# A change to a kernel

A Trainium2 kernel in Tile for eight cores. Each change is traced through the code before it is run; then its result is given, and at the end why.

## The inputs

From the reference program:

~~~python
D_MODEL = 1024
BATCH = 1
SEQ = 1024
DEPTH = 1
HEAD_DIM = 64
N_Q_HEADS = 8
N_KV_HEADS = 2
ATTN_WIDTH = N_Q_HEADS * HEAD_DIM
KV_WIDTH = N_KV_HEADS * HEAD_DIM
CONV_WIDTH = D_MODEL - ATTN_WIDTH
MIX_WIDTH = ATTN_WIDTH + CONV_WIDTH
CONV_KERNEL = 31
WINDOW = 128
BLOCK = 128
ROPE_THETA = 10000.0
EPS = 1e-6
IN_WIDTH = ATTN_WIDTH + 2 * KV_WIDTH + ATTN_WIDTH + 2 * CONV_WIDTH + CONV_WIDTH
kernel_name = "hybrid_swa_sink_conformer_adaln"
_drawn_inputs = setup_float32
def setup_float32(seed: int = 0) -> dict:
    key = jax.random.key(0)
    ks = jax.random.split(key, 16)
    f32 = jnp.float32
    n = lambda k, shape, s: jax.random.normal(k, shape, f32) * s
    return {
        "x": n(ks[0], (BATCH, SEQ, D_MODEL), 1.0),
        "c": n(ks[1], (BATCH, D_MODEL), 1.0),
        "w_ada": n(ks[2], (DEPTH, D_MODEL, 3 * D_MODEL), 0.5 * D_MODEL ** -0.5),
        "b_ada": n(ks[3], (DEPTH, 3 * D_MODEL), 0.02),
        "norm_w": 1.0 + n(ks[4], (DEPTH, D_MODEL), 0.02),
        "w_in": n(ks[5], (DEPTH, D_MODEL, IN_WIDTH), D_MODEL ** -0.5),
        "q_norm_w": 1.0 + n(ks[6], (DEPTH, HEAD_DIM), 0.02),
        "k_norm_w": 1.0 + n(ks[7], (DEPTH, HEAD_DIM), 0.02),
        "sinks": n(ks[8], (DEPTH, N_Q_HEADS), 0.5),
        "conv_w": n(ks[9], (DEPTH, CONV_KERNEL, CONV_WIDTH), CONV_KERNEL ** -0.5),
        "conv_b": n(ks[10], (DEPTH, CONV_WIDTH), 0.02),
        "ln_w": 1.0 + n(ks[11], (DEPTH, CONV_WIDTH), 0.02),
        "ln_b": n(ks[12], (DEPTH, CONV_WIDTH), 0.02),
        "w_out": n(ks[13], (DEPTH, MIX_WIDTH, D_MODEL), MIX_WIDTH ** -0.5),
    }
def setup_float32(seed=0):
    import zlib
    import numpy as np
    out = dict(_drawn_inputs(seed))
    spreads = {}
    factors = {'b_ada': 7.04,
     'norm_w': 8.0,
     'q_norm_w': 8.0,
     'k_norm_w': 8.0,
     'sinks': 64.0,
     'conv_b': 26.486,
     'ln_w': 39.335,
     'ln_b': 40.595}
    for name, (base, spread) in spreads.items():
        noise = np.random.default_rng([zlib.crc32(name.encode()), seed]).standard_normal(out[name].shape)
        drawn = base * np.exp(spread * noise) if base else spread * noise
        out[name] = __import__('jax').numpy.asarray(drawn.astype(out[name].dtype))
    for name, factor in factors.items():
        out[name] = (out[name] * factor).astype(out[name].dtype)
    return out
def setup_inputs():
    return {k: jnp.asarray(v).astype(jnp.bfloat16) for k, v in setup_float32(0).items()}
~~~

## The kernel

This version passes the check below.

~~~python
import contextlib
import numpy as np
import ml_dtypes
from concourse import bass, mybir
from concourse.libnrt import PhysicalAddress, get_dma_mask_from_physical, logical_to_physical_core_id
F32 = mybir.dt.float32
F32R = mybir.dt.float32r
BF16 = mybir.dt.bfloat16
I32 = mybir.dt.int32
ACT = mybir.ActivationFunctionType
ALU = mybir.AluOpType
AX = mybir.AxisListType
S, D, DH = 1024, 1024, 64
KT = D // 128
CK = 31
EPS = 1e-6
NEG = -1.0e30
GROUPS = [list(range(8))]
BF = ml_dtypes.bfloat16
def input_shard_spec():
    return {
        "w_ada": (None, ("core_a", "core_b", "hbm"), None),
        "c": (None, ("core_a", "core_b", "hbm")),
    }
def _tables():
    inv = 10000.0 ** (-np.arange(0, DH, 2, dtype=np.float32) / DH)
    ang = np.arange(S, dtype=np.float32)[:, None] * inv[None, :]
    cs = np.zeros((S, 128), np.float32)
    cs[:, 0:32] = cs[:, 32:64] = np.cos(ang)
    cs[:, 64:96] = -np.sin(ang)
    cs[:, 96:128] = np.sin(ang)
    qi = np.arange(128)[:, None]
    kj = np.arange(256)[None, :]
    dist = qi + 128 - kj
    ok = (dist >= 0) & (dist < 128)
    m = np.where(ok, 0.0, NEG).astype(np.float32)
    m0 = np.where(ok & (kj >= 128), 0.0, NEG).astype(np.float32)
    tab = np.zeros((8, 128, 256), np.float32)
    flg = np.zeros((8, 128, 4), np.float32)
    masks = np.zeros((8, 128, 2, 256), np.float32)
    for c in range(8):
        rg, g = c // 2, c % 2
        for b in range(2):
            tab[c, :, b * 128 : b * 128 + 128] = cs[rg * 256 + b * 128 : rg * 256 + b * 128 + 128]
        flg[c, :, 0] = 0.0 if rg == 0 else 1.0
        flg[c, :, 1] = 1.0 - g
        flg[c, :, 2] = g
        masks[c, :, 0] = m0 if rg == 0 else m
        masks[c, :, 1] = m
    return tab.reshape(8 * 128, 256), flg.reshape(8 * 128, 4), masks.reshape(8 * 128, 512).astype(BF)
class _InOrder:
    def __init__(self, tc, eng):
        self.tc, self.eng, self.prev = tc, eng, None
    def add(self, i):
        if self.prev is not None:
            self.tc.add_manual_dep(
                i.ins, self.prev.ins.name,
                mybir.DependencyInfo(mybir.DependencyClass.NoSync, mybir.DependencyReason.DATA), reason="issue order",
            )
        self.prev = i
        return i
    def __getattr__(self, name):
        call = getattr(self.eng, name)
        return lambda *a, **k: self.add(call(*a, **k))
def _route(arm, rank):
    me = arm.logical % 8
    base = arm.logical - me
    node = arm.node_id_4
    src = logical_to_physical_core_id(arm.logical, node)
    dst = logical_to_physical_core_id(base + rank, node)
    pa = PhysicalAddress.from_phys(dst, node_id=node)
    mask = get_dma_mask_from_physical(src, dst)
    return dict(pid=pa.pnc, routing_id=pa.rid, dma_engine_mask=mask), bin(mask).count("1")
def kernel(tc, ins, outs):
    nc = tc.nc
    V, SC, G, PE, SY = engines = [_InOrder(tc, e) for e in (nc.vector, nc.scalar, nc.gpsimd, nc.tensor, nc.sync)]
    tab_np, flg_np, mask_np = _tables()
    tab_d = nc.inline_tensor(tab_np, name="percore")
    flg_d = nc.inline_tensor(flg_np, name="flagtab")
    mask_d = nc.inline_tensor(mask_np, name="masktab")
    id_d = nc.inline_tensor(np.eye(128).astype(BF), name="identtab")
    pid = nc.partition_id()
    g = pid % 2
    oth = (pid + 1) % 2
    rg2 = (pid // 2) * 2
    x = ins["x"][0]
    w_in = ins["w_in"][0]
    w_out = ins["w_out"][0]
    w_ada = ins["w_ada"][0]
    out = outs[0][0]
    wcols = w_out.rearrange("k (c f) -> k c f", c=2)
    xcols = x.rearrange("k (c f) -> k c f", c=2)
    def after(dma, other):
        tc.add_manual_dep(
            dma.ins, other.ins.name,
            mybir.DependencyInfo(mybir.DependencyClass.Sync, mybir.DependencyReason.DATA), reason="hold bulk load",
        )
    with contextlib.ExitStack() as st:
        sb = st.enter_context(tc.sbuf_pool(name="sb", bufs=1))
        ps = st.enter_context(tc.psum_pool(name="ps", bufs=1))
        def T(shape, dt, name):
            return sb.tile(shape, dt, name=name)
        def B(bank, shape, name, dt=F32):
            return ps.tile(shape, dt, tag=f"b{bank}", name=name)
        cvec = T([128, 1], BF16, "cvec")
        ident = T([128, 128], BF16, "ident")
        wada = T([128, 2 * D], BF16, "wada")
        wadg = T([128, D], BF16, "wadg")
        xx = T([128, 3, D], BF16, "xx")
        vec = T([4 * KT, 128], BF16, "vec")
        lvec = T([6, 128], BF16, "lvec")
        cwn = T([CK, 256], BF16, "cwn")
        tab = T([128, 256], F32, "tab")
        flg = T([128, 4], F32, "flg")
        mask = T([128, 2, 256], BF16, "mask")
        wqk = T([128, 5, DH], BF16, "wqk")
        snk = T([128, 4], BF16, "snk")
        wqkv = T([128, KT, 384], BF16, "wqkv")
        wu = [T([128, KT, 256], BF16, f"wu{i}") for i in range(2)]
        wga = T([128, KT, 256], BF16, "wga")
        wgb = T([128, KT, 256], BF16, "wgb")
        wo = T([128, 2, 4, 512], BF16, "wo")
        xh = T([128, 2, 512], BF16, "xh")
        win_v = w_in.rearrange("(k p) c -> p k c", p=128)
        tiny = T([128, 1], F32, "tiny")
        mhalf = T([128, 5], F32, "mhalf")
        V.memset(mhalf[:], -0.5)
        G.dma_start(out=vec[3 * KT : 4 * KT, :], in_=ins["norm_w"][0].rearrange("(k p) -> k p", p=128))
        G.dma_start(out=ident[:], in_=id_d[:, :])
        SY.dma_start(out=wada[:, 0:D], in_=w_ada[:, 0:D])
        SC.dma_start(out=cvec[:], in_=ins["c"][0].rearrange("(p k) -> p k", k=1))
        SC.dma_start(out=wada[:, D : 2 * D], in_=w_ada[:, D : 2 * D])
        SC.activation(out=tiny[:], in_=mhalf[:, 0:1], func=ACT.Tanh)
        SC.dma_start(out=vec[0 : 3 * KT, :], in_=ins["b_ada"][0].rearrange("(k p) -> k p", p=128))
        for b in (1, 2):
            SY.dma_start(out=xx[:, b, :], in_=x[bass.ds((rg2 + b - 1) * 128, 128), :])
        for i in range(2):
            SY.dma_start(out=wqkv[:, 4 * i : 4 * i + 4, 0:256], in_=win_v[:, 4 * i : 4 * i + 4, bass.ds(g * 256, 256)])
        G.dma_start(out=cwn[:], in_=ins["conv_w"][0][:, bass.ds(g * 256, 256)])
        G.dma_start(out=flg[:], in_=flg_d[bass.ds(pid * 128, 128), :])
        onesf = T([128, 128], F32, "onesf")
        ones = T([128, 1], BF16, "ones")
        warm = T([128, 512], BF16, "warm")
        V.memset(warm[:], 0.0)
        V.memset(onesf[:], 1.0)
        V.memset(ones[:], 1.0)
        pw = B(0, [128, 512], "pw")
        def dummy(n):
            for _ in range(n):
                PE.matmul(out=pw[:], lhsT=warm[:, 0:128], rhs=warm[:], start=True, stop=True)
        dummy(8)
        every = [T([128, 2, 8, 256], BF16, f"every{b}") for b in range(2)]
        amine = T([128, 16], F32, "amine")
        aall = T([128, 8, 16], F32, "aall")
        gmine = T([128, 8], F32, "gmine")
        gall = T([128, 8, 8], F32, "gall")
        stm = [T([128, 2], F32, f"stm{b}") for b in range(2)]
        sto = [T([128, 2], F32, f"sto{b}") for b in range(2)]
        mix = [T([128, 4, 128], BF16, f"mix{b}") for b in range(2)]
        oto = [T([128, 4, 128], BF16, f"oth{b}") for b in range(2)]
        kvt = T([128, 384], BF16, "kvt")
        kvh = T([128, 192], BF16, "kvh")
        zt = T([128, 2, 30], BF16, "zt")
        zh = T([128, 2, 30], BF16, "zh")
        cc = st.enter_context(
            tc.collective(
                replica_groups=GROUPS, sems=19,
                shared_outs=[t[:] for t in (aall, gall, *sto, *oto, kvh, zh, *every)],
            )
        )
        sem_a, sem_s, sem_m, sem_h, sem_e = cc.sems[0], cc.sems[1:3], cc.sems[3:5], cc.sems[5:7], [[cc.sems[7 + 4 * b + 2 * c : 9 + 4 * b + 2 * c] for c in range(2)] for b in range(2)]
        sem_l = cc.sems[15:17]
        sem_g = cc.sems[17]
        sem_c = cc.sems[18]
        def pair_send(dst, src, sem):
            for arm in tc.SwitchCoreId([mybir.EngineType.Pool], n=128):
                r, cnt = _route(arm, (arm.logical % 8) ^ 1)
                cc.remote_dma(dst, src, remote_sem=sem, **r)
                cc.wait_inc(sem, cnt, acquire=[dst])
        def halo_send(parts, src_parts, sem, whole):
            for arm in tc.SwitchCoreId([mybir.EngineType.Pool], n=128):
                me = arm.logical % 8
                r, cnt = _route(arm, (me + 2) % 8)
                assert cnt in (8, 16)
                if cnt == 16:
                    cc.remote_dma(whole[0], whole[1], remote_sem=sem, **r)
                else:
                    for dst, src in zip(parts, src_parts):
                        cc.remote_dma(dst, src, remote_sem=sem, **r)
                cc.wait_inc(sem, 16, acquire=[whole[0]])
        cth = T([128, 1], F32, "cth")
        cact = T([128, 1], BF16, "cact")
        SC.activation(out=cth[:], in_=cvec[:], func=ACT.Tanh, scale=0.5)
        V.scalar_tensor_tensor(out=cact[:], in0=cth[:], scalar=1.0, in1=cvec[:], op0=ALU.add, op1=ALU.mult)
        ss = T([128, 3, 2], F32, "ss")
        rx = T([128, 3], F32, "rx")
        xn = T([128, 3, D], BF16, "xn")
        xT = T([128, KT, 256], BF16, "xT")
        hT = T([128, KT, 256], BF16, "hT")
        sq = T([128, 3, D], BF16, "sqx")
        vT = T([128, 4 * KT], F32, "vT")
        ada = T([128, 16], F32, "ada")
        lT = T([128, 6], F32, "lT")
        cw = T([128, 2, 32], BF16, "cw")
        cwf = T([128, 2, CK], F32, "cwf")
        id64 = T([128, 64], BF16, "id64")
        psm = B(1, [128, 104], "psm", BF16)
        pada = B(2, [128, 16], "pada")
        def sumsq(b):
            SC.activation(out=sq[:, b, 0:512], in_=xx[:, b, 0:512], func=ACT.Square, accum_out=ss[:, b, 0:1])
            V.tensor_tensor_reduce(
                out=sq[:, b, 512:D], in0=xx[:, b, 512:D], in1=xx[:, b, 512:D], scale=1.0, scalar=D * EPS,
                op0=ALU.mult, op1=ALU.add, accum_out=ss[:, b, 1:2],
            )
        def ss_add(b):
            V.tensor_tensor(out=ss[:, b, 0:1], in0=ss[:, b, 0:1], in1=ss[:, b, 1:2], op=ALU.add)
        def power(b):
            G.tensor_tensor(out=rx[:, b : b + 1], in0=ss[:, b, 0:1], in1=mhalf[:, 0:1], op=ALU.pow)
        def norm(b):
            V.tensor_scalar(out=xn[:, b, :], in0=xx[:, b, :], scalar1=rx[:, b : b + 1], scalar2=32.0, op0=ALU.mult, op1=ALU.mult)
        def transp(b):
            pts = [B((3, 4)[b - 1], [128, KT, 128], "ptx", BF16)] if b == 1 else [B(4 + h, [128, KT // 2, 128], "ptx", BF16) for h in range(2)]
            n = KT // len(pts)
            for k in range(KT):
                PE.transpose(out=pts[k // n][:, k % n, :], in_=xn[:, b, k * 128 : k * 128 + 128], identity=ident[:])
            return pts
        V.tensor_tensor(out=id64[:], in0=ident[:, 0:64], in1=ident[:, 64:128], op=ALU.add)
        for j in range(8):
            PE.matmul(out=pada[:, j : j + 1], lhsT=wada[:, j * 128 : j * 128 + 128], rhs=cact[:], start=True, stop=True)
        PE.transpose(out=psm[:, 64:96], in_=vec[:], identity=ident[0 : 4 * KT, 0 : 4 * KT])
        for j in range(8, 16):
            mv_last = PE.matmul(out=pada[:, j : j + 1], lhsT=wada[:, j * 128 : j * 128 + 128], rhs=cact[:], start=True, stop=True)
        sumsq(1)
        V.tensor_scalar(out=vT[:, 0:24], in0=psm[:, 64:88], scalar1=0.125, scalar2=None, op0=ALU.mult)
        V.tensor_copy(out=vT[:, 24:32], in_=psm[:, 88:96])
        nwT = vT[:, 24:32]
        ss_add(1)
        power(1)
        held = V.scalar_tensor_tensor(out=amine[:], in0=pada[:], scalar=0.5, in1=vT[:, 0:16], op0=ALU.mult, op1=ALU.add)
        cc.remote_dma_broadcast_einops(aall[:], amine[:], remote_sem=sem_a, repeat="R p f -> S p R f")
        G.add(cc.last_trigger)
        cc.wait_inc(sem_a, 16, acquire=[aall[:]])
        dummy(8)
        sumsq(2)
        ss_add(2)
        norm(1)
        px1 = transp(1)
        power(2)
        norm(2)
        px2 = transp(2)
        for ct in range(2):
            PE.transpose(out=psm[:, 32 * ct : 32 * ct + CK], in_=cwn[:, ct * 128 : ct * 128 + 128], identity=ident[0:CK, 0:CK])
        SC.copy(out=xT[:, :, 0:128], in_=px1[0][:])
        s1 = T([128, KT], F32, "s1")
        V.tensor_reduce(out=ada[:], in_=aall[:].rearrange("p r j -> p j r"), axis=AX.X, op=ALU.add)
        V.scalar_tensor_tensor(out=s1[:], in0=ada[:, 8:16], scalar=1.0, in1=nwT, op0=ALU.add, op1=ALU.mult)
        V.tensor_copy(out=xT[:, 0:4, 128:256], in_=px2[0][:])
        SC.copy(out=xT[:, 4:8, 128:256], in_=px2[1][:])
        dg = T([128, 2, CK, 64], BF16, "dg")
        def diag(ct, a, e):
            n = e - a
            G.tensor_tensor(
                out=dg[:, ct, a:e, :], in0=id64[:].unsqueeze(1).broadcast_to([128, n, 64]),
                in1=cw[:, ct, a:e].unsqueeze(2).broadcast_to([128, n, 64]), op=ALU.mult,
            )
        def gate_send():
            pgv = B(3, [128, 8], "pgv")
            for j in range(8):
                PE.matmul(out=pgv[:, j : j + 1], lhsT=wadg[:, j * 128 : j * 128 + 128], rhs=cact[:], start=True, stop=True)
            done = V.scalar_tensor_tensor(out=gmine[:], in0=pgv[:], scalar=0.5, in1=vT[:, 16:24], op0=ALU.mult, op1=ALU.add)
            cc.remote_dma_broadcast_einops(gall[:], gmine[:], remote_sem=sem_g, repeat="R p f -> S p R f")
            G.add(cc.last_trigger)
            cc.wait_inc(sem_g, 16, acquire=[gall[:]])
            return done
        def diag_act(ct, a, e):
            for k in range(a, e):
                SC.activation(out=dg[:, ct, k, :], in_=id64[:], func=ACT.Copy, scale=cwf[:, ct, k : k + 1])
        def cw_ready():
            V.tensor_copy(out=cwf[:], in_=cw[:, :, 0:CK])
        for i in range(2):
            d0 = SY.dma_start(out=wqkv[:, :, 256 + i * 64 : 320 + i * 64], in_=win_v[:, :, bass.ds(g * 64 + 512 + i * 128, 64)])
            after(d0, held)
        for j, nm in ((0, "conv_b"), (2, "ln_w"), (4, "ln_b")):
            SY.dma_start(
                out=lvec[j : j + 2, :].rearrange("r (c q) -> r c q", c=2),
                in_=ins[nm][0][bass.ds(g * 256, 256)].rearrange("(c r q) -> r c q", c=2, r=2),
            )
        SY.dma_start(out=wqk[:, 0:4, :], in_=ins["q_norm_w"][0:1, :].broadcast_to([4, DH]).partition_broadcast(128))
        SY.dma_start(out=wqk[:, 4, :], in_=ins["k_norm_w"][0].partition_broadcast(128))
        SY.dma_start(out=tab[:], in_=tab_d[bass.ds(pid * 128, 128), :])
        SY.dma_start(out=wu[1][:], in_=win_v[:, :, bass.ds(g * 256 + 1792, 256)])
        SY.dma_start(out=wu[0][:], in_=win_v[:, :, bass.ds(g * 256 + 1280, 256)])
        SY.dma_start(out=wadg[:], in_=w_ada[:, 2 * D : 3 * D])
        SY.dma_start(out=mask[:].rearrange("p a b -> p (a b)"), in_=mask_d[bass.ds(pid * 128, 128), :])
        SY.dma_start(out=snk[:], in_=ins["sinks"][0][bass.ds(g * 4, 4)].partition_broadcast(128))
        SY.dma_start(out=wga[:], in_=win_v[:, :, bass.ds(g * 256 + 768, 256)])
        SY.dma_start(out=wgb[:], in_=win_v[:, :, bass.ds(g * 256 + 2304, 256)])
        def load_wo(i, other=None):
            for o, idx in ((0, g), (1, oth)):
                for ct in range(2):
                    if i < 2 and ct:
                        continue
                    n, row = (128, idx * 256 + i * 128) if i < 2 else (64, idx * 256 + 512 + ct * 128 + (i - 2) * 64)
                    d = SY.dma_start(
                        out=wo[ct * 64 : ct * 64 + n, o, i, :].rearrange("p (c f) -> p c f", c=2),
                        in_=wcols[bass.ds(row, n), :, bass.ds(g * 256, 256)],
                    )
                    if other is not None:
                        after(d, other)
                        other = None
        def late_loads(other):
            load_wo(0, other)
            load_wo(1)
            load_wo(2)
            load_wo(3)
            for b in range(2):
                SY.dma_start(
                    out=xh[:, b, :].rearrange("p (c f) -> p c f", c=2), in_=xcols[bass.ds(rg2 * 128 + b * 128, 128), :, bass.ds(g * 256, 256)],
                )
        pq = {1: B(6, [128, 256], "pq1"), 2: B(7, [128, 256], "pq2")}
        pkv = B(0, [128, 2, 128], "pkv")
        V.tensor_scalar(
            out=cw[:, :, 0:CK], in0=psm[:, 0:64].rearrange("p (c k) -> p c k", c=2)[:, :, 0:CK], scalar1=0.5, scalar2=None, op0=ALU.mult
        )
        diag(0, 0, 16)
        for k in range(KT):
            V.tensor_scalar(out=hT[:, k, :], in0=xT[:, k, :], scalar1=s1[:, k : k + 1], scalar2=ada[:, k : k + 1], op0=ALU.mult, op1=ALU.add)
            for b in (1, 2):
                PE.matmul(out=pq[b][:], lhsT=hT[:, k, b * 128 - 128 : b * 128], rhs=wqkv[:, k, 0:256], start=k == 0, stop=k == KT - 1)
        PE.transpose(out=psm[:, 96:102], in_=lvec[:], identity=ident[0:6, 0:6])
        V.tensor_copy(out=lT[:], in_=psm[:, 96:102])
        cw_ready()
        for b in range(2):
            for k in range(KT):
                PE.matmul(out=pkv[:, b, :], lhsT=hT[:, k, b * 128 : b * 128 + 128], rhs=wqkv[:, k, 256:384], start=k == 0, stop=k == KT - 1)
        gsum = T([128, 8], F32, "gsum")
        gs = T([128, 2, 2], F32, "gs")
        gt = T([128, 2, 2], F32, "gt")
        gdg = T([128, 4, 128], F32, "gdg")
        gbc = T([128, 512], F32, "gbc")
        qT = T([128, 2, 2, 128], BF16, "qT")
        R = {}
        def rope(name, src, n, w, tabs):
            d = R[name] = {k: T([128, n, DH], F32, f"{k}{name}") for k in ("sq", "tw", "ra", "rb")}
            d.update({k: T([128, n], F32, f"{k}{name}") for k in ("rs", "ry")})
            d["rot"] = T([128, n, DH] if n == 4 else [128, n, 2, DH], BF16, f"rot{name}")
            d.update(src=src, n=n, w=w, tabs=tabs)
        for b in (1, 2):
            rope(
                b, pq[b][:].rearrange("p (h d) -> p h d", h=4), 4, wqk[:, 0:4, :],
                lambda a, w, b=b: tab[:, b * 128 - 128 + a : b * 128 - 128 + a + w].unsqueeze(1).broadcast_to([128, 4, w]),
            )
        rope(
            "k", pkv[:, :, 0:DH], 2, wqk[:, 4:5, :].broadcast_to([128, 2, DH]),
            lambda a, w: tab[:].rearrange("p (b f) -> p b f", b=2)[:, :, a : a + w],
        )
        def rope_sq(b):
            SC.activation(out=R[b]["sq"][:], in_=R[b]["src"], func=ACT.Square)
            if b == "k":
                for i in range(2):
                    SC.copy(out=kvt[:, 320 - 64 * i : 384 - 64 * i], in_=pkv[:, i, DH:128])
        def rope_eps(b):
            V.tensor_scalar(out=R[b]["rs"][:], in0=R[b]["rs"][:], scalar1=DH * EPS, scalar2=None, op0=ALU.add)
        def rope_pow(b):
            d = R[b]
            G.tensor_tensor(out=d["ry"][:], in0=d["rs"][:], in1=mhalf[:, 0 : d["n"]], op=ALU.pow)
        def rope_read(b):
            d = R[b]
            tw, tb = d["tw"], d["tabs"]
            V.tensor_tensor(out=tw[:], in0=d["src"], in1=d["w"], op=ALU.mult)
        def rope_sum(b):
            d = R[b]
            V.tensor_reduce(out=d["rs"][:], in_=d["sq"][:], axis=AX.X, op=ALU.add)
        def rope_mul(b):
            d = R[b]
            tw, ra, rb, tb = d["tw"], d["ra"], d["rb"], d["tabs"]
            E = G if b == 1 else V
            E.tensor_tensor(out=ra[:], in0=tw[:], in1=tb(0, 64), op=ALU.mult)
            E.tensor_tensor(out=rb[:, :, 0:32], in0=tw[:, :, 32:64], in1=tb(64, 32), op=ALU.mult)
            E.tensor_tensor(out=rb[:, :, 32:64], in0=tw[:, :, 0:32], in1=tb(96, 32), op=ALU.mult)
        def rope_add(b):
            d = R[b]
            V.tensor_tensor(out=d["ra"][:], in0=d["ra"][:], in1=d["rb"][:], op=ALU.add)
        def rope_end(b):
            d = R[b]
            if b == "k":
                V.tensor_tensor(
                    out=d["rot"][:], in0=d["ra"][:].unsqueeze(2).broadcast_to([128, 2, 2, DH]),
                    in1=d["ry"][:].unsqueeze(2).unsqueeze(3).broadcast_to([128, 2, 2, DH]), op=ALU.mult,
                )
            else:
                V.tensor_tensor(out=d["rot"][:], in0=d["ra"][:], in1=d["ry"][:].unsqueeze(2).broadcast_to([128, 4, DH]), op=ALU.mult)
        def rope_transp(b):
            rot = R[b]["rot"]
            n = 2
            pt = B({"k": 7, 2: 6, 1: 6}[b], [128, n, 128], "ptq", BF16)
            for i in range(n):
                src = rot[:, i].rearrange("p a d -> p (a d)") if b == "k" else rot[:, 2 * i : 2 * i + 2, :].rearrange("p a d -> p (a d)")
                PE.transpose(out=pt[:, i, :], in_=src, identity=ident[:])
            (V.tensor_copy if b == 1 else SC.copy)(out=kvt[:, 0:256].rearrange("p (i f) -> p i f", i=2) if b == "k" else qT[:, b - 1], in_=pt[:])
        z = T([128, 2, 288], BF16, "z")
        pu = {}
        th = [T([128, 256], F32, f"th{i}") for i in range(2)]
        def proj_u(half, ct, bank):
            p = pu[half, ct] = B(bank, [128, 256], f"pu{half}{ct}")
            for k in range(KT):
                PE.matmul(
                    out=p[:], lhsT=wu[half][:, k, ct * 128 : ct * 128 + 128], rhs=hT[:, k, :], start=k == 0, stop=k == KT - 1
                )
            if half == 1:
                SC.activation(out=th[ct][:], in_=p[:], func=ACT.Tanh, scale=0.5)
        def glu(ct):
            V.scalar_tensor_tensor(out=z[:, ct, 30:286], in0=th[ct][:], scalar=1.0, in1=pu[0, ct][:], op0=ALU.add, op1=ALU.mult)
        sm = T([128, 2, 4, 258], F32, "sm")
        negsink = T([128, 4], F32, "negsink")
        A = {}
        def scores(b):
            d = A[b] = {k: T([128, 4], F32, f"{k}{b}") for k in ("negm", "den", "rden")}
            d["pb"] = T([128, 4, 258], BF16, f"pb{b}")
            d["pT"] = T([128, 4, 2, 128], BF16, f"pT{b}")
            d["psc"] = [B(e + 4 * (1 - b), [128, 2, 256], f"psc{e}") for e in range(2)]
            for i in range(2):
                for e in range(2):
                    lhsT = qT[e * 64 : e * 64 + 64, b, i, :]
                    if b:
                        PE.matmul(out=d["psc"][e][:, i, :], lhsT=lhsT, rhs=kvt[e * 64 : e * 64 + 64, 0:256], start=True, stop=True)
                        continue
                    for j, keys in enumerate((kvh, kvt)):
                        PE.matmul(
                            out=d["psc"][e][:, i, j * 128 : j * 128 + 128], lhsT=lhsT, rhs=keys[e * 64 : e * 64 + 64, 0:128], start=True, stop=True
                        )
        def smax(b, hs, mx=True, ex=True):
            d = A[b]
            negm, den, pb = d["negm"], d["den"], d["pb"]
            for h in hs:
                if mx:
                    smax_v(b, h)
                if ex:
                    SC.activation(out=pb[:, h, 0:257], in_=sm[:, b, h, 0:257], func=ACT.Exp, scale=-1.0, bias=negm[:, h : h + 1], accum_out=den[:, h : h + 1])
        def smax_v(b, h):
            d = A[b]
            negm = d["negm"]
            V.tensor_tensor_reduce(
                out=sm[:, b, h, 0:256], in0=d["psc"][h % 2][:, h // 2, :], in1=mask[:, b, :], scale=-8.0, scalar=negsink[:, h : h + 1],
                op0=ALU.add, op1=ALU.min, accum_out=negm[:, h : h + 1],
            )
        def soft(b, hs):
            d = A[b]
            hr = slice(hs[0], hs[-1] + 1)
            V.reciprocal(out=d["rden"][:, hr], in_=d["den"][:, hr])
            for h in hs:
                V.tensor_scalar(out=d["pb"][:, h, 0:256], in0=d["pb"][:, h, 0:256], scalar1=d["rden"][:, h : h + 1], scalar2=None, op0=ALU.mult)
        def ptrans_out(b):
            SC.copy(out=A[b]["pT"][:], in_=A[b]["ppt"][:])
        def ptrans(b):
            d = A[b]
            ppt = d["ppt"] = B(7, [128, 4, 2, 128], f"ppt{b}", BF16)
            for h in range(4):
                for q in range(2):
                    PE.transpose(out=ppt[:, h, q, :], in_=d["pb"][:, h, q * 128 : q * 128 + 128], identity=ident[:])
        def po_tile(b):
            A[b]["po"] = B((5, 6)[b], [128, 256], f"po{b}")
        def av(b, hs):
            d = A[b]
            vals = ((kvh[:, 128:192], kvt[:, 320:384]), (kvt[:, 320:384], kvt[:, 256:320]))
            po = d["po"][:, 0:256].rearrange("p (i f) -> p i f", i=2)
            for h in hs:
                i, e = h // 2, h % 2
                for q in range(2):
                    PE.matmul(out=po[e * 64 : e * 64 + 64, i, :], lhsT=vals[b][q], rhs=d["pT"][:, h, q, :], start=q == 0, stop=q == 1)
        zc = [T([128, 2, 128], BF16, f"zc{b}") for b in range(2)]
        zq = [T([128, 2, 128], BF16, f"zq{b}") for b in range(2)]
        pz = []
        def conv(b, k0=0, k1=CK):
            if not pz:
                pz.extend(B(2 + r, [128, 512], f"pz{r}") for r in range(2))
            for k in range(k0, k1):
                for ct in range(2):
                    for r in range(2):
                        PE.matmul(
                            out=pz[r][64 * ct : 64 * ct + 64, b * 128 : b * 128 + 128], lhsT=dg[64 * r : 64 * r + 64, ct, k, :],
                            rhs=z[64 * r : 64 * r + 64, ct, k + 128 * b : k + 128 * b + 128], start=k == 0, stop=k == CK - 1,
                            tile_position=(64 * r, 64 * ct), skip_group_check=True,
                        )
        def conv_out(b, *ops):
            c0 = b * 128
            for op in ops:
                if op == "a":
                    SC.activation(out=zc[b][:, 0, :], in_=pz[0][:, c0 : c0 + 128], func=ACT.Identity, bias=lT[:, 0:1])
                elif op == "A":
                    SC.activation(out=zq[b][:, 0, :], in_=zc[b][:, 0, :], func=ACT.Square)
                elif op == "e":
                    for r in range(2):
                        V.tensor_scalar(out=zc[b][:, r, :], in0=pz[r][:, c0 : c0 + 128], scalar1=lT[:, r : r + 1], scalar2=None, op0=ALU.add)
                elif op == "E":
                    V.tensor_tensor(out=zq[b][:], in0=zc[b][:], in1=zc[b][:], op=ALU.mult)
                elif op == "d":
                    V.tensor_scalar(out=zc[b][:, 1, :], in0=pz[1][:, c0 : c0 + 128], scalar1=lT[:, 1:2], scalar2=None, op0=ALU.add)
                else:
                    V.tensor_tensor(out=zq[b][:, 1, :], in0=zc[b][:, 1, :], in1=zc[b][:, 1, :], op=ALU.mult)
        def stats_out(b):
            pst = pstt[b]
            V.tensor_scalar(out=stm[b][:, 0:1], in0=pst[:, 0:1], scalar1=1.0 / 512, scalar2=None, op0=ALU.mult)
            V.tensor_scalar(out=stm[b][:, 1:2], in0=pst[:, 1:2], scalar1=1.0 / 512, scalar2=EPS / 2, op0=ALU.mult, op1=ALU.add)
        pstt = {}
        def stats(b, out=True):
            pst = pstt[b] = B((4, 7)[b], [128, 2], f"pst{b}")
            for q, src in ((0, zc[b]), (1, zq[b])):
                for r in range(2):
                    PE.matmul(out=pst[:, q : q + 1], lhsT=src[:, r, :], rhs=ones[:], start=r == 0, stop=r == 1)
            if out:
                stats_out(b)
        mv = [T([128, 2], F32, f"mv{b}") for b in range(2)]
        var = [T([128, 1], F32, f"var{b}") for b in range(2)]
        rl = [T([128, 1], F32, f"rl{b}") for b in range(2)]
        ldg = [T([128, 2, 128], F32, f"ldg{b}") for b in range(2)]
        zn = [T([128, 2, 128], F32, f"zn{b}") for b in range(2)]
        zl = [T([128, 2, 128], BF16, f"zl{b}") for b in range(2)]
        def ln_var(b, *steps):
            if 0 in steps:
                V.tensor_tensor(out=mv[b][:], in0=stm[b][:], in1=sto[b][:], op=ALU.add)
            if 1 in steps:
                V.scalar_tensor_tensor(out=var[b][:], in0=mv[b][:, 0:1], scalar=-1.0, in1=mv[b][:, 0:1], op0=ALU.mult, op1=ALU.mult)
            if 2 in steps:
                V.tensor_scalar(out=var[b][:], in0=var[b][:], scalar1=mv[b][:, 1:2], scalar2=EPS, op0=ALU.add, op1=ALU.max)
        def ln_pow(b):
            G.tensor_tensor(out=rl[b][:], in0=var[b][:], in1=mhalf[:, 0:1], op=ALU.pow)
        def ln_bcast(b, q):
            PE.matmul(
                out=pz[b][:, 256 + 128 * q : 384 + 128 * q], lhsT=onesf[:].bitcast(F32R), rhs=ldg[b][:, q, :].bitcast(F32R), start=True, stop=True, skip_group_check=True,
            )
            return pz[b][:, 256 + 128 * q : 384 + 128 * q].unsqueeze(1).broadcast_to([128, 2, 128])
        def ln_mean_diag(b):
            SC.activation(out=ldg[b][:, 0, :], in_=ident[:], func=ACT.Copy, scale=mv[b][:, 0:1])
        def ln_mean(b):
            V.tensor_tensor(out=zn[b][:], in0=zc[b][:], in1=ln_bcast(b, 0), op=ALU.subtract)
        def ln_rstd(b):
            V.tensor_scalar(out=ldg[b][:, 1, :], in0=ident[:], scalar1=rl[b][:], scalar2=None, op0=ALU.mult)
            V.tensor_tensor(out=zn[b][:], in0=zn[b][:], in1=ln_bcast(b, 1), op=ALU.mult)
        def ln_silu(b):
            for r in range(2):
                SC.activation(out=zl[b][:, r], in_=zn[b][:, r], func=ACT.Silu, scale=lT[:, 2 + r : 3 + r], bias=lT[:, 4 + r : 5 + r])
        def mix_conv(b):
            return V.tensor_tensor(out=mix[b][:, 2:4, :], in0=zl[b][:], in1=sg[b][:, 2:4, :], op=ALU.mult)
        sg = [T([128, 4, 128], F32, f"sg{b}") for b in range(2)]
        pgt = {}
        def gate(b, n, halves=(0, 1)):
            if b not in pgt:
                pgt[b] = B(1 - b, [128, 4, 128], f"pgt{b}")
            p = pgt[b]
            rows = slice(b * 128, b * 128 + 128)
            for i in halves:
                for k in range(KT):
                    if n == "a":
                        PE.matmul(out=p[:, i, :], lhsT=wga[:, k, i * 128 : i * 128 + 128], rhs=hT[:, k, rows], start=k == 0, stop=k == KT - 1)
                        continue
                    for ct in range(2):
                        c0 = ct * 128 + i * 64
                        PE.matmul(
                            out=p[64 * ct : 64 * ct + 64, 2 + i, :], lhsT=wgb[:, k, c0 : c0 + 64], rhs=hT[:, k, rows],
                            start=k == 0, stop=k == KT - 1, tile_position=(0, 64 * ct), skip_group_check=True,
                        )
        def silu(b):
            SC.activation(out=sg[b][:], in_=pgt[b][:], func=ACT.Silu)
        def mix_attn(b):
            V.tensor_tensor(
                out=mix[b][:, 0:2, :], in0=A[b]["po"][:, 0:256].rearrange("p (i f) -> p i f", i=2), in1=sg[b][:, 0:2, :], op=ALU.mult
            )
        def gate_diag():
            gv = gsum[:].rearrange("p (c g j) -> p c g j", c=2, g=2)
            V.tensor_scalar(out=gt[:], in0=gv[:, :, 0, :], scalar1=flg[:, 1:2], scalar2=None, op0=ALU.mult)
            V.scalar_tensor_tensor(out=gs[:], in0=gv[:, :, 1, :], scalar=flg[:, 2:3], in1=gt[:], op0=ALU.mult, op1=ALU.add)
            G.tensor_tensor(
                out=gdg[:], in0=ident[:].unsqueeze(1).broadcast_to([128, 4, 128]), in1=gs[:].rearrange("p c j -> p (c j)").unsqueeze(2).broadcast_to([128, 4, 128]), op=ALU.mult
            )
        gate_t = []
        def gate_out():
            pg = B(5, [128, 512], "pg")
            PE.matmul(out=pg[:], lhsT=onesf[:].bitcast(F32R), rhs=gdg[:].rearrange("p k c -> p (k c)").bitcast(F32R), start=True, stop=True)
            gate_t.append(pg)
        out_v = out.rearrange("(rg b p) (c g f) -> b p rg c g f", b=2, p=128, c=2, g=2)
        py = {}
        yg = [T([128, 512], F32, f"yg{b}") for b in range(2)]
        wog = T([128, 4, 512], BF16, "wog")
        def fold(i, e=G):
            e.tensor_tensor(out=wog[:, i, :], in0=wo[:, 1, i, :], in1=gbc[:], op=ALU.mult)
        def contract(b, o, parts):
            for c in range(2 if o else 1):
                cols = slice(c * 256, c * 256 + 256) if o else slice(0, 512)
                if (b, o, c) not in py:
                    bank = ((4, 3), (7, 6))[c][b] if o else 1 - b
                    py[b, o, c] = B(bank, [128, cols.stop - cols.start], f"py{b}{o}{c}")
                    if o:
                        PE.matmul(out=py[b, o, c][:], lhsT=ident[:], rhs=xh[:, b, cols], start=True, stop=False)
                for i in parts:
                    PE.matmul(
                        out=py[b, o, c][:], lhsT=(mix, oto)[o][b][:, i, :], rhs=wog[:, i, cols] if o else wo[:, 0, i, cols],
                        start=i == parts[0] and o == 0, stop=i == parts[-1],
                    )
        def residual_mul(b):
            V.tensor_tensor(out=yg[b][:], in0=py[b, 0, 0][:], in1=gbc[:], op=ALU.mult)
        def residual(b):
            for c in range(2):
                V.tensor_tensor(out=every[b][:, c, 0, :], in0=py[b, 1, c][:], in1=yg[b][:, c * 256 : c * 256 + 256], op=ALU.add)
        def finish(b, pair=()):
            q = nc.sync
            for arm in tc.SwitchCoreId([mybir.EngineType.Pool, mybir.EngineType.SP], n=128):
                rank = arm.logical % 8
                sent = []
                ev = every[b][:].rearrange("p c (rg g) f -> p c rg (g f)", g=2)
                if not rank:
                    own = q.dma_start(out=out_v[b][:, 0, :, 0], in_=every[b][:, :, 0, :])
                    if pair:
                        after(own, mixed)
                for c in range(2):
                    if rank:
                        r, cnt = _route(arm, 0)
                        cc.remote_dma(every[b][:, c, rank, :], every[b][:, c, 0, :], remote_sem=sem_e[b][c][min(rank // 2, 1)], local_sem=sem_l[b], **r)
                        sent.append(cnt)
                        continue
                    for part, ranks in enumerate((range(1, 2), range(2, 8))):
                        total = 0
                        for k in ranks:
                            src = logical_to_physical_core_id(arm.logical + k, arm.node_id_4)
                            dst = logical_to_physical_core_id(arm.logical, arm.node_id_4)
                            total += bin(get_dma_mask_from_physical(src, dst)).count("1")
                        cc.wait_inc(sem_e[b][c][part], total, acquire=[every[b][:, c, ranks[0] : ranks[-1] + 1, :]])
                        if part:
                            q.dma_start(out=out_v[b][:, 1:4, c].rearrange("p rg g f -> p rg (g f)"), in_=ev[:, c, 1:4])
                        else:
                            q.dma_start(out=out_v[b][:, 0, c, 1], in_=every[b][:, c, 1, :])
                for dst, src, sem in pair:
                    r, cnt = _route(arm, rank ^ 1)
                    cc.remote_dma(dst, src, remote_sem=sem, **r)
                    cc.wait_inc(sem, cnt, acquire=[dst])
                if rank and not b:
                    for l in sem_l:
                        cc.wait_inc(l, sum(sent), acquire_for_writing=[every[sem_l.index(l)][:, :, 0, :]], block_collective=True)
        F, L = 1, 0
        QF, QL = 2, 1
        diag(1, 0, 16)
        rope_read(QF)
        rope_read(QL)
        rope_sq(QF)
        rope_sq(QL)
        diag_act(0, 24, 28)
        proj_u(1, 0, 1)
        proj_u(0, 0, 4)
        rope_mul(QL)
        rope_mul(QF)
        rope_sum(QF)
        rope_eps(QF)
        rope_pow(QF)
        rope_read("k")
        rope_sq("k")
        rope_add(QF)
        diag(0, 16, 24)
        rope_mul("k")
        rope_sum(QL)
        rope_sum("k")
        rope_eps(QL)
        rope_eps("k")
        rope_pow("k")
        rope_pow(QL)
        rope_end(QF)
        rope_add("k")
        glu(0)
        diag_act(0, 28, CK)
        proj_u(1, 1, 2)
        rope_transp(QF)
        rope_end("k")
        diag_act(1, 24, 26)
        SC.activation(out=negsink[:], in_=snk[:], func=ACT.Copy, scale=-1.0)
        for b in range(2):
            SC.activation(out=sm[:, b, :, 256], in_=snk[:], func=ACT.Copy, scale=-1.0)
        diag(1, 16, 24)
        proj_u(0, 1, 5)
        rope_add(QL)
        rope_transp("k")
        halo_send((kvh[:, 0:96], kvh[:, 96:192]), (kvt[:, 128:224], kvt[:, 224:320]), sem_h[0], (kvh[:], kvt[:, 128:320]))
        diag_act(1, 26, CK)
        glu(1)
        V.tensor_copy(out=zt[:], in_=z[:, :, 256:286])
        halo_send((zh[:, 0, :], zh[:, 1, :]), (zt[:, 0, :], zt[:, 1, :]), sem_h[1], (zh[:], zt[:]))
        rope_end(QL)
        late_loads(gate_send())
        scores(F)
        conv(F, 0, 8)
        smax(F, (0, 1))
        rope_transp(QL)
        smax(F, (2,))
        conv(F, 8, 20)
        smax(F, (3,))
        scores(L)
        smax(L, (0, 1), ex=False)
        conv(F, 20, CK)
        conv_out(F, "a", "A")
        conv_out(F, "d", "D")
        smax(L, (0, 1), mx=False)
        V.tensor_scalar(out=z[:, :, 0:30], in0=zh[:], scalar1=flg[:, 0:1], scalar2=None, op0=ALU.mult)
        V.tensor_reduce(out=gsum[:], in_=gall[:].rearrange("p r j -> p j r"), axis=AX.X, op=ALU.add)
        gate(F, "a", (0,))
        stats(F)
        pair_send(sto[F][:], stm[F][:], sem_s[F])
        gate_diag()
        smax(L, (2, 3))
        SC.activation(out=tiny[:], in_=mhalf[:, 0:1], func=ACT.Silu)
        soft(F, (0, 1, 2, 3))
        gate(F, "a", (1,))
        conv(L, 0, 16)
        gate_out()
        conv(L, 16, CK)
        SC.copy(out=gbc[:], in_=gate_t[0][:])
        ln_var(F, 0, 1, 2)
        V.tensor_scalar(out=ldg[F][:, 0, :], in0=ident[:], scalar1=mv[F][:, 0:1], scalar2=None, op0=ALU.mult)
        ln_pow(F)
        ln_mean(F)
        ptrans(F)
        ptrans_out(F)
        ln_rstd(F)
        conv_out(L, "e", "E")
        gate(F, "b")
        ln_silu(F)
        stats(L)
        pair_send(sto[L][:], stm[L][:], sem_s[L])
        po_tile(F)
        av(F, (0, 1, 2, 3))
        fold(0)
        fold(1)
        fold(3, V)
        silu(F)
        mix_attn(F)
        mix_conv(F)
        pair_send(oto[F][:], mix[F][:], sem_m[F])
        gate(L, "a")
        gate(L, "b")
        silu(L)
        soft(L, (0, 1))
        ln_var(L, 0, 1, 2)
        V.tensor_scalar(out=ldg[L][:, 0, :], in0=ident[:], scalar1=mv[L][:, 0:1], scalar2=None, op0=ALU.mult)
        ln_pow(L)
        soft(L, (2, 3))
        ln_mean(L)
        ln_rstd(L)
        ptrans(L)
        ptrans_out(L)
        fold(2)
        contract(F, 1, ())
        contract(F, 0, (0, 1, 2, 3))
        ln_silu(L)
        residual_mul(F)
        po_tile(L)
        av(L, (0, 1, 2, 3))
        mixed = mix_conv(L)
        mix_attn(L)
        contract(F, 1, (0, 1, 2, 3))
        contract(L, 1, ())
        residual(F)
        contract(L, 0, (2, 3, 0, 1))
        finish(F, [(oto[L][:], mix[L][:], sem_m[L])])
        residual_mul(L)
        contract(L, 1, (0, 1, 2, 3))
        residual(L)
        finish(L)
~~~

## The check

Each version is built for the chip and then run in the instruction-level simulator with its race detector on. The run must end, and the outputs must be finite and agree with the reference within bounds. A version can fail by a data race, a semaphore race, a deadlock, NaN or inf, wrong values, a read of memory that it has not written, or a refusal by the build. The simulator fills memory that was never written with NaN and refuses most reads of bytes that still belong to an earlier tile. Tile gives a tile its slot at its first write; tiles of one tag take their slots in the order in which the code first writes them, while other ready work may be reordered; a deadlock over slots is found when the kernel is built.

## Change 1, to the kernel above

~~~diff
--- before.py
+++ after.py
@@ -204,7 +204,7 @@
         cw = T([128, 2, 32], BF16, "cw")
         cwf = T([128, 2, CK], F32, "cwf")
         id64 = T([128, 64], BF16, "id64")
-        psm = B(1, [128, 104], "psm", BF16)
+        psm = B(1, [128, 96], "psm", BF16)
         pada = B(2, [128, 16], "pada")
         def sumsq(b):
             SC.activation(out=sq[:, b, 0:512], in_=xx[:, b, 0:512], func=ACT.Square, accum_out=ss[:, b, 0:1])
@@ -280,17 +280,17 @@
         for i in range(2):
             d0 = SY.dma_start(out=wqkv[:, :, 256 + i * 64 : 320 + i * 64], in_=win_v[:, :, bass.ds(g * 64 + 512 + i * 128, 64)])
             after(d0, held)
+        SY.dma_start(out=wu[1][:], in_=win_v[:, :, bass.ds(g * 256 + 1792, 256)])
+        SY.dma_start(out=wqk[:, 0:4, :], in_=ins["q_norm_w"][0:1, :].broadcast_to([4, DH]).partition_broadcast(128))
+        SY.dma_start(out=wqk[:, 4, :], in_=ins["k_norm_w"][0].partition_broadcast(128))
+        SY.dma_start(out=tab[:], in_=tab_d[bass.ds(pid * 128, 128), :])
+        SY.dma_start(out=wu[0][:], in_=win_v[:, :, bass.ds(g * 256 + 1280, 256)])
+        SY.dma_start(out=wadg[:], in_=w_ada[:, 2 * D : 3 * D])
         for j, nm in ((0, "conv_b"), (2, "ln_w"), (4, "ln_b")):
             SY.dma_start(
                 out=lvec[j : j + 2, :].rearrange("r (c q) -> r c q", c=2),
                 in_=ins[nm][0][bass.ds(g * 256, 256)].rearrange("(c r q) -> r c q", c=2, r=2),
             )
-        SY.dma_start(out=wqk[:, 0:4, :], in_=ins["q_norm_w"][0:1, :].broadcast_to([4, DH]).partition_broadcast(128))
-        SY.dma_start(out=wqk[:, 4, :], in_=ins["k_norm_w"][0].partition_broadcast(128))
-        SY.dma_start(out=tab[:], in_=tab_d[bass.ds(pid * 128, 128), :])
-        SY.dma_start(out=wu[1][:], in_=win_v[:, :, bass.ds(g * 256 + 1792, 256)])
-        SY.dma_start(out=wu[0][:], in_=win_v[:, :, bass.ds(g * 256 + 1280, 256)])
-        SY.dma_start(out=wadg[:], in_=w_ada[:, 2 * D : 3 * D])
         SY.dma_start(out=mask[:].rearrange("p a b -> p (a b)"), in_=mask_d[bass.ds(pid * 128, 128), :])
         SY.dma_start(out=snk[:], in_=ins["sinks"][0][bass.ds(g * 4, 4)].partition_broadcast(128))
         SY.dma_start(out=wga[:], in_=win_v[:, :, bass.ds(g * 256 + 768, 256)])
@@ -327,8 +327,6 @@
             V.tensor_scalar(out=hT[:, k, :], in0=xT[:, k, :], scalar1=s1[:, k : k + 1], scalar2=ada[:, k : k + 1], op0=ALU.mult, op1=ALU.add)
             for b in (1, 2):
                 PE.matmul(out=pq[b][:], lhsT=hT[:, k, b * 128 - 128 : b * 128], rhs=wqkv[:, k, 0:256], start=k == 0, stop=k == KT - 1)
-        PE.transpose(out=psm[:, 96:102], in_=lvec[:], identity=ident[0:6, 0:6])
-        V.tensor_copy(out=lT[:], in_=psm[:, 96:102])
         cw_ready()
         for b in range(2):
             for k in range(KT):
@@ -451,7 +449,8 @@
             for h in hs:
                 V.tensor_scalar(out=d["pb"][:, h, 0:256], in0=d["pb"][:, h, 0:256], scalar1=d["rden"][:, h : h + 1], scalar2=None, op0=ALU.mult)
         def ptrans_out(b):
-            SC.copy(out=A[b]["pT"][:], in_=A[b]["ppt"][:])
+            SC.copy(out=A[b]["pT"][:, 0:2], in_=A[b]["ppt"][:, 0:2])
+            V.tensor_copy(out=A[b]["pT"][:, 2:4], in_=A[b]["ppt"][:, 2:4])
         def ptrans(b):
             d = A[b]
             ppt = d["ppt"] = B(7, [128, 4, 2, 128], f"ppt{b}", BF16)
@@ -535,7 +534,6 @@
         def ln_mean(b):
             V.tensor_tensor(out=zn[b][:], in0=zc[b][:], in1=ln_bcast(b, 0), op=ALU.subtract)
         def ln_rstd(b):
-            V.tensor_scalar(out=ldg[b][:, 1, :], in0=ident[:], scalar1=rl[b][:], scalar2=None, op0=ALU.mult)
             V.tensor_tensor(out=zn[b][:], in0=zn[b][:], in1=ln_bcast(b, 1), op=ALU.mult)
         def ln_silu(b):
             for r in range(2):
@@ -675,87 +673,94 @@
             SC.activation(out=sm[:, b, :, 256], in_=snk[:], func=ACT.Copy, scale=-1.0)
         diag(1, 16, 24)
         proj_u(0, 1, 5)
-        rope_add(QL)
+        late_loads(gate_send())
+        plv = B(2, [128, 6], "plv", BF16)
+        PE.transpose(out=plv[:], in_=lvec[:], identity=ident[0:6, 0:6])
+        V.tensor_copy(out=lT[:], in_=plv[:])
         rope_transp("k")
         halo_send((kvh[:, 0:96], kvh[:, 96:192]), (kvt[:, 128:224], kvt[:, 224:320]), sem_h[0], (kvh[:], kvt[:, 128:320]))
         diag_act(1, 26, CK)
         glu(1)
         V.tensor_copy(out=zt[:], in_=z[:, :, 256:286])
         halo_send((zh[:, 0, :], zh[:, 1, :]), (zt[:, 0, :], zt[:, 1, :]), sem_h[1], (zh[:], zt[:]))
+        rope_add(QL)
+        conv(F, 0, 8)
+        scores(F)
         rope_end(QL)
-        late_loads(gate_send())
-        scores(F)
-        conv(F, 0, 8)
         smax(F, (0, 1))
+        conv(F, 8, 16)
         rope_transp(QL)
         smax(F, (2,))
-        conv(F, 8, 20)
-        smax(F, (3,))
+        conv(F, 16, CK)
+        smax(F, (3,), ex=False)
         scores(L)
-        smax(L, (0, 1), ex=False)
-        conv(F, 20, CK)
+        gate(F, "a", (0,))
         conv_out(F, "a", "A")
         conv_out(F, "d", "D")
-        smax(L, (0, 1), mx=False)
+        smax(F, (3,), mx=False)
         V.tensor_scalar(out=z[:, :, 0:30], in0=zh[:], scalar1=flg[:, 0:1], scalar2=None, op0=ALU.mult)
         V.tensor_reduce(out=gsum[:], in_=gall[:].rearrange("p r j -> p j r"), axis=AX.X, op=ALU.add)
-        gate(F, "a", (0,))
         stats(F)
         pair_send(sto[F][:], stm[F][:], sem_s[F])
         gate_diag()
-        smax(L, (2, 3))
+        smax(L, (0, 1, 2, 3))
         SC.activation(out=tiny[:], in_=mhalf[:, 0:1], func=ACT.Silu)
-        soft(F, (0, 1, 2, 3))
+        conv(L, 0, 24)
+        gate_out()
+        conv(L, 24, CK)
+        ln_var(F, 0, 1, 2)
+        ln_pow(F)
+        V.tensor_scalar(out=ldg[F][:, 0, :], in0=ident[:], scalar1=mv[F][:, 0:1], scalar2=None, op0=ALU.mult)
+        soft(F, (0,))
+        ln_mean(F)
         gate(F, "a", (1,))
-        conv(L, 0, 16)
-        gate_out()
-        conv(L, 16, CK)
-        SC.copy(out=gbc[:], in_=gate_t[0][:])
-        ln_var(F, 0, 1, 2)
-        V.tensor_scalar(out=ldg[F][:, 0, :], in0=ident[:], scalar1=mv[F][:, 0:1], scalar2=None, op0=ALU.mult)
-        ln_pow(F)
-        ln_mean(F)
-        ptrans(F)
-        ptrans_out(F)
+        V.tensor_scalar(out=ldg[F][:, 1, :], in0=ident[:], scalar1=rl[F][:], scalar2=None, op0=ALU.mult)
+        conv_out(L, "a", "A")
+        conv_out(L, "d", "D")
         ln_rstd(F)
-        conv_out(L, "e", "E")
-        gate(F, "b")
-        ln_silu(F)
+        gate(F, "b", (0,))
+        soft(F, (1, 2, 3))
         stats(L)
         pair_send(sto[L][:], stm[L][:], sem_s[L])
-        po_tile(F)
-        av(F, (0, 1, 2, 3))
+        ln_silu(F)
+        SC.copy(out=gbc[:], in_=gate_t[0][:])
+        gate(F, "b", (1,))
+        ptrans(F)
+        silu(F)
         fold(0)
         fold(1)
         fold(3, V)
-        silu(F)
+        ptrans_out(F)
+        po_tile(F)
+        av(F, (0, 1, 2, 3))
+        soft(L, (0, 1))
         mix_attn(F)
         mix_conv(F)
         pair_send(oto[F][:], mix[F][:], sem_m[F])
         gate(L, "a")
+        ln_var(L, 0, 1, 2)
+        ln_pow(L)
+        V.tensor_scalar(out=ldg[L][:, 0, :], in0=ident[:], scalar1=mv[L][:, 0:1], scalar2=None, op0=ALU.mult)
+        soft(L, (2, 3))
+        ln_mean(L)
+        ptrans(L)
+        V.tensor_scalar(out=ldg[L][:, 1, :], in0=ident[:], scalar1=rl[L][:], scalar2=None, op0=ALU.mult)
+        ptrans_out(L)
+        ln_rstd(L)
+        fold(2)
+        contract(F, 0, (0, 1, 2, 3))
+        residual_mul(F)
+        ln_silu(L)
+        contract(F, 1, ())
+        contract(F, 1, (0, 1, 3, 2))
         gate(L, "b")
         silu(L)
-        soft(L, (0, 1))
-        ln_var(L, 0, 1, 2)
-        V.tensor_scalar(out=ldg[L][:, 0, :], in0=ident[:], scalar1=mv[L][:, 0:1], scalar2=None, op0=ALU.mult)
-        ln_pow(L)
-        soft(L, (2, 3))
-        ln_mean(L)
-        ln_rstd(L)
-        ptrans(L)
-        ptrans_out(L)
-        fold(2)
-        contract(F, 1, ())
-        contract(F, 0, (0, 1, 2, 3))
-        ln_silu(L)
-        residual_mul(F)
         po_tile(L)
         av(L, (0, 1, 2, 3))
+        residual(F)
         mixed = mix_conv(L)
         mix_attn(L)
-        contract(F, 1, (0, 1, 2, 3))
         contract(L, 1, ())
-        residual(F)
         contract(L, 0, (2, 3, 0, 1))
         finish(F, [(oto[L][:], mix[L][:], sem_m[L])])
         residual_mul(L)
~~~

### Trace

1. Hunks in order.
 - `psm` shrinks from 104 to 96 columns (bank 1).
 - The SY loads are reordered: `wu[1]` goes first, and the three `lvec` loads go after `wadg`.
 - The `lvec` transpose and the `lT` copy leave the projection section.
 - `ptrans_out` is split: SC copies heads 0-1 and V copies heads 2-3 of `ppt` (bank 7).
 - `ln_rstd` loses its write of `ldg[b][:, 1, :]`.
 - The main schedule is rewritten. `gate_send` moves before the halo sends, and a new tile `plv` sits in bank 2. `conv`, `scores`, `gate`, `soft`, `conv_out(L)`, `gate(L, "b")` and `residual(F)` move, and the order of `contract(F, 1)` changes.

2. Does anything still touch `psm` at column 96 or beyond? The remaining accesses are `psm[:, 64:96]`, `psm[:, 64:88]`, `psm[:, 88:96]`, `psm[:, 32 * ct : 32 * ct + CK]` (0-30 and 32-62) and `psm[:, 0:64]`. All lie below 96. In bounds.

3. Is `lT` written before its first read? `V.tensor_copy(out=lT[:], in_=plv[:])` stands before both halo sends. The first readers are `conv_out(F, "a", "A")` and `"d"`, much later. `lvec` rows 0-5 are filled by three loads of two rows each, all printed before the transpose. `plv` is [128,6] bf16, matching the bf16 input, and its count of 6 is even. The Trainium skill's PSUM page says a 2-byte transpose writes pairs of slots, so an odd count would spoil a half-word; 6 at unit step from a bank start gives aligned words. Legal.

4. Bank 2 by first write: `pada`, `pu11`, `plv`, `pz0`. `pada` is read by `held`. `pu11` is read by the tanh inside `proj_u(1, 1, 2)`, on SC ahead of anything that needs `plv`. `plv` is read by the V copy, which follows the gate STT on V. That STT needs PE matmuls printed before the transpose. `pz0` is first written at `conv(F, 0, 8)`, after all of these. No cycle here.

5. Bank 3: `ptx` (read by the SC copy into `xT`), `pgv`, `pz1`, then `py11`. `pgv` is written in `gate_send` and read by its STT before any conv. `wadg` is loaded by an SY DMA with no dependence on the gate. Nothing in front of `gate_send` waits on it.

6. Can the Pool queue hang with `cc.wait_inc(sem_g, 16, ...)` before the halo sends? Each core sends `gmine` from `wadg`, `cact` and `vT`, none of which needs a halo. All eight cores therefore reach their trigger before their wait. The halo sends follow, using their own `sem_h[0]` and `sem_h[1]`. Pool work wanted by earlier PE steps, `diag(1, 16, 24)` and `rope_mul(QL)`, is issued ahead of the trigger. No hang, and no semaphore is shared.

7. Does `conv(F, 0, 8)` ahead of `scores(F)` read unwritten `z`? F is 1, so columns run from k+128 to k+255: 128-255 at k=0, 143-270 at k=15, 158-285 at k=30. `glu` fills 30-285. Taps 0-23 of `dg` come from Pool and 24-30 from SC `diag_act`, the last before `glu(1)`. `conv(L)` at k=0 reads 0-127 and follows the `z[:, :, 0:30]` write. Covered.

8. Banks 0 and 1. Bank 0: `pw`, `pkv`, `psc0` of F, `pgt1`, `py100`. `gate(F, "a", (0,))` needs heads 0 and 2 read by `smax_v`; those stand earlier on V. Head 3 uses `psc1` in bank 1, and its V part is printed before `scores(L)`. Bank 1: `psm`, `pu10`, `psc1` of F, `pgt0`, `py000`. `gate(L, "a")` follows that head 3 read, and `silu(L)` precedes `contract(L, 0, ...)`. Every holder is released by an earlier line.

9. Banks 4 to 7.
 - Bank 4: `ptx`, `pu00`, `psc0` of L, `pst0`, `py010`. `smax(L, (0, 1, 2, 3))` precedes `stats(L)`.
 - Bank 5: `ptx`, `pu01`, `psc1` of L, `pg`, `po0`. `gate_out` follows that smax, and the SC copy into `gbc` precedes `av(L)`.
 - Bank 6: `pq1`, two `ptq`, `po1`, `py111`. `mix_attn(F)` precedes `contract(F, 1, ())`.
 - Bank 7: `pq2`, `ptq`, `pst1`, `ppt1`, `ppt0`, `py011`. `ptrans(L)` stands after both halves of `ptrans_out(F)`.
 Slots turn over without a loop.

10. Is the split `ptrans_out` a PSUM collision? SC and V both read bank 7 on all quadrants, and the PSUM page warns that even two readers on one bank and quadrant collide. Both read the same tile, and Tile serializes any same-bank pair of two engines within a tensor. The halves `[:, 0:2]` and `[:, 2:4]` cover all four heads of `pT`. A bf16 PSUM read is legal for both engines. The overlap is ordered away.

11. Is `ldg[b][:, 1, :]` written before `ln_bcast(b, 1)`? For F the V write stands after `ln_pow(F)` and before `ln_rstd(F)`. For L it stands between `ptrans(L)` and `ptrans_out(L)`, again after `ln_pow(L)`. Both blocks keep their writer, and `rl` is ordered by a tracked dependency from Pool to V.

12. `has_written` hazards: `ln_bcast(F, 0)` uses start=True in `pz[1]`, which clears bits across that bank. `conv(L, 24, CK)` is already printed, and matmuls complete in program order, so no conv group is open. `conv_out(L)` reads data, which clearing bits leaves intact. `gate(F)` opens its parts one after another, each closed before the next start. In `gate "b"` the two `ct` groups lie in different quadrants. Sums survive.

13. Row tiles: `conv` alternates r=0 into `pz[0]` and r=1 into `pz[1]`. `scores` separates e by bank. The new neighbours, `conv` then `scores(F)` and `scores(L)` then `gate(F, "a")`, write different banks. No two row tiles of one tiling mode meet in one bank.

14. Softmax and conv pieces: `smax(F, (3,), ex=False)` then `mx=False` gives one max and one Exp. `soft(F, (0,))` and `soft(F, (1, 2, 3))` cover all heads before `ptrans(F)`. `conv_out(L, "a", "A")` and `"d", "D"` fill both halves of `zc[0]` and `zq[0]` before `stats(L)`. Nothing is left out.

15. Tail: `contract(F, 1, ())` opens with `ident` times `xh`. `contract(F, 1, (0, 1, 3, 2))` adds four parts and stops on 2, with `fold(2)` printed earlier. PE waits there for `oto[F]`, which the peer sends after `mix_conv(F)`, itself needing only earlier PE work. `ln_pow(L)` sits behind that Pool wait but feeds nothing the send needs. `residual(F)` has `yg` from `residual_mul(F)`. `mixed` is still bound before `finish(F, ...)`.

16. SC and V around F: SC runs `conv_out(L)`, `ln_silu(F)`, `gbc`, `silu(F)`, then its `pT` half. V runs `ln_rstd(F)`, `soft`, `stats_out(L)`, `fold(3, V)`, its `pT` half, then `mix_attn(F)`. Each waits only on earlier-printed work. Acyclic.

17. Weighing: no fault was found. The riskiest new access is the two-engine read of `ppt` in bank 7, closed by Tile's serialization within one tensor. Second is `plv` in bank 2, closed by its V copy printed before the first conv. The forecast is that the version passes.

Verdict before the run: it passes the check (chance of passing: 89 in 100).

### Result

The version passed the check.

## Why change 1 passed

A near version deadlocked:

~~~text
concourse.bass_interp.DeadlockException: Deadlock detected!
Tile pu10_389 (needed by I-390, InstMatmult from kernel.py::64) is waiting for a slot of tag 'b1' of pool 'ps' (bufs=1); all of that tag's slots are held by psm_195.
If the tiles on a line above must be live at the same time, raise bufs= for their tag or give some of them another tag.
Core 0, ins I-391, InstMatmult from kernel.py::64 deadlocked waiting for instruction I-390, InstMatmult from kernel.py::64 to start in instruction I-391
Core 0, ins I-392, InstMatmult from kernel.py::64 deadlocked waiting for instruction I-391, InstMatmult from kernel.py::64 to start in instruction I-392
[cut]
~~~

From that version to this one (the hunks that bear on the fault; one other is left out):

~~~diff
--- before.py
+++ after.py
@@ -675,4 +675,7 @@
         proj_u(0, 1, 5)
         late_loads(gate_send())
+        plv = B(2, [128, 6], "plv", BF16)
+        PE.transpose(out=plv[:], in_=lvec[:], identity=ident[0:6, 0:6])
+        V.tensor_copy(out=lT[:], in_=plv[:])
         rope_transp("k")
         halo_send((kvh[:, 0:96], kvh[:, 96:192]), (kvt[:, 128:224], kvt[:, 224:320]), sem_h[0], (kvh[:], kvt[:, 128:320]))
@@ -686,75 +689,74 @@
         rope_end(QL)
         smax(F, (0, 1))
-        PE.transpose(out=psm[:, 96:102], in_=lvec[:], identity=ident[0:6, 0:6])
-        V.tensor_copy(out=lT[:], in_=psm[:, 96:102])
         conv(F, 8, 16)
         rope_transp(QL)
         smax(F, (2,))
         conv(F, 16, CK)
-        smax(F, (3,))
+        smax(F, (3,), ex=False)
         scores(L)
         gate(F, "a", (0,))
         conv_out(F, "a", "A")
         conv_out(F, "d", "D")
+        smax(F, (3,), mx=False)
         V.tensor_scalar(out=z[:, :, 0:30], in0=zh[:], scalar1=flg[:, 0:1], scalar2=None, op0=ALU.mult)
-        smax(L, (0,))
         V.tensor_reduce(out=gsum[:], in_=gall[:].rearrange("p r j -> p j r"), axis=AX.X, op=ALU.add)
         stats(F)
         pair_send(sto[F][:], stm[F][:], sem_s[F])
         gate_diag()
-        smax(L, (1, 2, 3))
+        smax(L, (0, 1, 2, 3))
         SC.activation(out=tiny[:], in_=mhalf[:, 0:1], func=ACT.Silu)
-        soft(F, (0, 1, 2, 3))
-        conv(L, 0, 20)
+        conv(L, 0, 24)
         gate_out()
-        conv(L, 20, CK)
+        conv(L, 24, CK)
+        ln_var(F, 0, 1, 2)
+        ln_pow(F)
+        V.tensor_scalar(out=ldg[F][:, 0, :], in0=ident[:], scalar1=mv[F][:, 0:1], scalar2=None, op0=ALU.mult)
+        soft(F, (0,))
+        ln_mean(F)
         gate(F, "a", (1,))
-        ln_var(F, 0, 1, 2)
-        V.tensor_scalar(out=ldg[F][:, 0, :], in0=ident[:], scalar1=mv[F][:, 0:1], scalar2=None, op0=ALU.mult)
-        ln_pow(F)
-        conv_out(L, "d")
+        V.tensor_scalar(out=ldg[F][:, 1, :], in0=ident[:], scalar1=rl[F][:], scalar2=None, op0=ALU.mult)
         conv_out(L, "a", "A")
-        ln_mean(F)
+        conv_out(L, "d", "D")
+        ln_rstd(F)
+        gate(F, "b", (0,))
+        soft(F, (1, 2, 3))
+        stats(L)
+        pair_send(sto[L][:], stm[L][:], sem_s[L])
+        ln_silu(F)
+        SC.copy(out=gbc[:], in_=gate_t[0][:])
+        gate(F, "b", (1,))
         ptrans(F)
-        SC.copy(out=gbc[:], in_=gate_t[0][:])
-        V.tensor_scalar(out=ldg[F][:, 1, :], in0=ident[:], scalar1=rl[F][:], scalar2=None, op0=ALU.mult)
-        conv_out(L, "D")
-        stats(L)
-        ln_rstd(F)
-        pair_send(sto[L][:], stm[L][:], sem_s[L])
-        gate(F, "b")
+        silu(F)
+        fold(0)
+        fold(1)
+        fold(3, V)
         ptrans_out(F)
-        ln_silu(F)
         po_tile(F)
         av(F, (0, 1, 2, 3))
-        fold(0)
-        fold(1)
-        silu(F)
         soft(L, (0, 1))
         mix_attn(F)
-        soft(L, (2, 3))
         mix_conv(F)
         pair_send(oto[F][:], mix[F][:], sem_m[F])
+        gate(L, "a")
+        ln_var(L, 0, 1, 2)
+        ln_pow(L)
+        V.tensor_scalar(out=ldg[L][:, 0, :], in0=ident[:], scalar1=mv[L][:, 0:1], scalar2=None, op0=ALU.mult)
+        soft(L, (2, 3))
+        ln_mean(L)
+        ptrans(L)
+        V.tensor_scalar(out=ldg[L][:, 1, :], in0=ident[:], scalar1=rl[L][:], scalar2=None, op0=ALU.mult)
+        ptrans_out(L)
+        ln_rstd(L)
+        fold(2)
         contract(F, 0, (0, 1, 2, 3))
-        ln_var(L, 0, 1, 2)
-        V.tensor_scalar(out=ldg[L][:, 0, :], in0=ident[:], scalar1=mv[L][:, 0:1], scalar2=None, op0=ALU.mult)
-        ln_pow(L)
-        fold(2)
-        fold(3, V)
-        ln_mean(L)
-        V.tensor_scalar(out=ldg[L][:, 1, :], in0=ident[:], scalar1=rl[L][:], scalar2=None, op0=ALU.mult)
-        ln_rstd(L)
-        gate(L, "a")
+        residual_mul(F)
+        ln_silu(L)
         contract(F, 1, ())
-        residual_mul(F)
         contract(F, 1, (0, 1, 3, 2))
         gate(L, "b")
-        ptrans(L)
-        ptrans_out(L)
         silu(L)
-        ln_silu(L)
-        residual(F)
         po_tile(L)
         av(L, (0, 1, 2, 3))
+        residual(F)
         mixed = mix_conv(L)
         mix_attn(L)
~~~

The riskiest move takes the `lvec` transpose past `proj_u(1, 0, 1)`. Bank 1 is tag `b1`, and the message gives its pool `bufs=1`. There `pu10` is first written after `psm`, so `psm` must see its last access before that matmul. In this version it does: the last accesses are the tap transposes and the `cw` scaling from `psm[:, 0:64]`, both printed before the projections. The late transpose writes `plv` in bank 2, after the tanh has read `pu11` and before `conv(F, 0, 8)` first writes `pz0`.

The near version kept `PE.transpose(out=psm[:, 96:102], ...)` and its copy after `smax(F, (0, 1))`. `psm` could then not be released until a transpose that the `PE` wrapper's issue order puts behind the matmul needing the slot. The message names this pair: `pu10_389`, needed by I-390, waits while `psm_195` holds the tag. I-391 and I-392 follow I-390.

The rule is that a slot is freed only after all accessors of its tile; the message shows the slot still held. In the first kernel the `psm` transpose stood before `cw_ready()`, ahead of `pu10`. The new order of conv, softmax and tail work also ran clean in the simulator; on a chip, not run.

The trace in hindsight. The forecast was right, but the decisive slot was closed only in bulk. Step 8 lists `psm`, `pu10` and says "Every holder is released by an earlier line"; step 2 tests columns, not when `psm` dies. Step 4 does close `plv`.

Step 5 ends bank 3 with "`py11`"; the tile is `py110`.

Step 6, "reach their trigger before their wait", and step 15, "sits behind that Pool wait", are false: these `wait_inc` calls execute nothing on Pool; later uses of `gall` and `oto[F]` wait for their counts. `ln_pow(L)` is not held. Step 6 also says that `diag(1, 16, 24)` and `rope_mul(QL)` are "wanted by earlier PE steps"; the PE steps that first use them, `conv(F, 16, CK)` and `rope_transp(QL)`, are printed after `gate_send`.

The pass settles, for the simulator only, the split `ppt` read and the moved `ldg` writes.

To carry over. When a late access to an early PSUM tile is moved in a pool with one slot per tag, check that it still precedes, on the in-order engine, the first write of the next tile of that tag.
